# A change to a kernel

A Trainium2 kernel in raw Bass. Each change is traced through the code before it is run; then its result is given, and at the end why.

## The inputs

From the reference program:

~~~python
D_MODEL = 1024
BATCH = 1
SEQ = 1024
DEPTH = 1
DEC_BATCH = 8
DEC_SEQ = 4
PAST_LEN = 2048
PAGE_SIZE = 128
ATT_WIDTH = D_MODEL // 2
CONV_WIDTH = D_MODEL - ATT_WIDTH
DIFF_HEAD_DIM = 64
ATT_V_DIM = 2 * DIFF_HEAD_DIM
N_ATT_HEADS = ATT_WIDTH // ATT_V_DIM
IN_COLS = 3 * ATT_WIDTH + 2 * CONV_WIDTH
CONV_K = 31
N_BUCKETS = 32
MAX_DISTANCE = 128
N_MEM = 256
N_X_HEADS = 4
X_HEAD_DIM = D_MODEL // N_X_HEADS
D_FF = ((8 * D_MODEL + 3 * 256 - 1) // (3 * 256)) * 256
Q_BLOCK = 128
RMS_EPS = 1e-6
LN_EPS = 1e-5
ATT_SCALE = DIFF_HEAD_DIM ** -0.5
X_SCALE = X_HEAD_DIM ** -0.5
kernel_name = "hymba_diffattn_conformer_step"
~~~

The reference program's inputs, by name, type and shape:

~~~text
x_prompt: float32 [1, 1024, 1024]
x_sample: float32 [8, 4, 1024]
mem_prompt: float32 [1, 256, 1024]
cache_k: float32 [1, 160, 128, 4, 128]
cache_v: float32 [1, 160, 128, 4, 128]
state_conv: float32 [1, 8, 30, 512]
cache_mem_k: float32 [1, 8, 256, 4, 256]
cache_mem_v: float32 [1, 8, 256, 4, 256]
page_table: int32 [8, 16]
rel_bias_table: float32 [32, 4]
norm_mix_pre: float32 [1, 1024]
norm_mix_post: float32 [1, 1024]
w_in: float32 [1, 1024, 2560]
lambda_q1: float32 [1, 64]
lambda_k1: float32 [1, 64]
lambda_q2: float32 [1, 64]
lambda_k2: float32 [1, 64]
subln_g: float32 [1, 128]
dw_w: float32 [1, 31, 512]
dw_b: float32 [1, 512]
conv_ln_g: float32 [1, 512]
conv_ln_b: float32 [1, 512]
beta_att: float32 [1, 512]
beta_conv: float32 [1, 512]
w_out: float32 [1, 1024, 1024]
norm_x_pre: float32 [1, 1024]
norm_x_post: float32 [1, 1024]
w_xq: float32 [1, 1024, 1024]
w_xk: float32 [1, 1024, 1024]
w_xv: float32 [1, 1024, 1024]
w_xo: float32 [1, 1024, 1024]
norm_ffn_pre: float32 [1, 1024]
norm_ffn_post: float32 [1, 1024]
w_gate: float32 [1, 1024, 2816]
w_up: float32 [1, 1024, 2816]
w_down: float32 [1, 2816, 1024]
~~~

## The kernel

This version passes the check below. Parts that the changes do not touch are left out, as marked.

~~~python
import math
from contextlib import ExitStack
import numpy as np
import concourse.bass as bass
from concourse import mybir
F32 = mybir.dt.float32
F32R = mybir.dt.float32r
I32 = mybir.dt.int32
ALU = mybir.AluOpType
ACT = mybir.ActivationFunctionType
AX = mybir.AxisListType
ds = bass.ds
P = 128
D = 1024
TP = 1024
DB, DS = 8, 4
TS = DB * DS
T = TP + TS
KT = D // P
CHUNK = T // 3
NH = 4
CT = 4
CK = 31
PAGES = 16
NBUCKET = 32
NMEM = 256
DFF = 2816
QT = TP // P
ROWS = 8
SC = DB * NH * ROWS
SCALE = 64 ** -0.5
XSCALE = 256 ** -0.5
LAM_INIT = 0.8 - 0.6 * math.exp(0.0)
RMS_EPS, LN_EPS = 1e-6, 1e-5
MASKED = -1e30
GROUPS = [8, 8, 6]
PHASES = [("in", 10), ("out", 4), ("mem", 8), ("xq", 4), ("xo", 4),
# ... lines 38 to 44 left out
ALL_TILES = 2 * _n
VROW = {"mix_pre": 0, "mix_post": 8, "x_pre": 16, "x_post": 24, "ffn_pre": 32, "ffn_post": 40,
        "subln": 48, "dw_b": 49, "ln_g": 53, "ln_b": 57, "b_att": 61, "b_conv": 65}
NVEC = 69
# ... lines 49 to 67 left out
def hymba_step(nc, io):
    ctx = ExitStack()
    with ctx:
        def sem(name):
            return ctx.enter_context(nc.semaphore(name))
        base = (nc.sbuf_base + 31) // 32 * 32
        XB = KT * T * 4
        R1, R2A, R2B, R3 = base, base + 2 * XB, base + 3 * XB, base + 4 * XB
        RW = R3 + XB
        RC = RW + 32768
        TB4 = T * 4
        def at(name, shape, dt, off):
            return nc.alloc_sbuf_tensor_at(name, shape, dt, offset=off)
        XH = at("XH", [P, KT, T], F32R, R1)
        XL = at("XL", [P, KT, T], F32R, R1 + XB)
        H = at("H", [P, KT, T], F32, R2A)
        QK = at("QK", [P, KT, T], F32, R2A)
        Y = at("Y", [P, KT, T], F32, R3)
        HH = at("HH", [P, 8, T], F32R, R2A)
        HL = at("HL", [P, 8, T], F32R, R2B)
        RAW = [at(f"RAW{i}", [P, 8, 256], F32, RW + 8192 * i) for i in range(2)]
        WH = [at(f"WH{i}", [P, 8, P], F32R, RW + 16384 + 4096 * i) for i in range(2)]
        WL = [at(f"WL{i}", [P, 8, P], F32R, RW + 24576 + 4096 * i) for i in range(2)]
        IDENT = at("IDENT", [P, P], F32, RC)
        ONES = at("ONES", [P, P], F32, RC + 512)
        VECS = at("VECS", [P, 72], F32, RC + 1024)
        DW = at("DW", [P, 128], F32, RC + 1312)
        SMALL = at("SMALL", [P, 128], F32, RC + 1824)
        BIAST = at("BIAST", [P, NH, 256], F32, RC + 2336)
        TA = at("TA", [P, T], F32, RC + 2336)
        TB = at("TB", [P, T], F32, RC + 2336 + TB4)
        SB15 = at("SB15", [P, NH, 2, DS], F32, RC + 6432)
        NB = at("NB", [TS, DS, NH], F32, RC + 6560)
        KTOK = at("KTOK", [P, QT, P], F32, RC + 6656)
        SNEW = at("SNEW", [TS, SC], F32, RC + 6656)
        DG = at("DG", [P, 2, P], F32, RC + 6656 + 1024)
        PM = at("PM", [P, SC], F32, RC + 6656 + 2048)
        MB = at("MB", [P, SC], F32, RC + 6656 + 3072)
        VROWS = at("VROWS", [NVEC, P], F32, R1)
        DWROWS = at("DWROWS", [CK * CT, P], F32, R1 + 512)
        LROWS = at("LROWS", [1, 4, 64], F32, R1 + 1024)
        TAB = at("TAB", [NBUCKET + 1, NH], F32, R1 + 2048)
        HOT = at("HOT", [NBUCKET + 1, 1024], F32, R1 + 2304)
        BVEC = at("BVEC", [NH, 384], F32, R1 + 6400)
        STATE = at("STATE", [120, 2, 512], F32, R1 + 8192)
        XIN = [at(f"XIN{i}", [P, D], F32, R3 + 4096 * i) for i in range(4)]
        XSIN = at("XSIN", [TS, D], F32, R3 + 16384)
        GP = at("GP", [P, CT, CK - 1 + TP], F32, R2B)
        GS = at("GS", [P, CT, DB, CK - 1 + DS], F32, R2B + 16864)
        ST = [at(f"ST{i}", [P, T], F32, R2B + 21216 + TB4 * i) for i in range(2)]
        KNEW = at("KNEW", [TS, 512], F32, R2B + 21216 + 2 * TB4)
        VNEW = at("VNEW", [TS, 512], F32, R2B + 21216 + 2 * TB4 + 2048)
        VTOK = at("VTOK", [P, QT, 512], F32, R3)
        CY = at("CY", [P, CT, T], F32, R3 + 16384)
        PT = at("PT", [P, P], I32, R2B + 21216 + 2 * TB4)[64:65, :]
        OTHER = at("OTHER", [TS, DB], F32, RC + 1824 + 352)
        VS = at("VS", [P, NH, TS], F32, R3 + 33280)
        OSB = at("OSB", [P, P], F32, R3 + 33280)
        PG = at("PG", [P, PAGES, 512], F32, R1)
        SALL = at("SALL", [P, DB, PAGES * NH * ROWS], F32, R1 + 32768)
        CNEW = at("CNEW", [P, CT, TS], F32, R1 + 36864)
        CTOK = at("CTOK", [TS, 2, 512], F32, R1 + 32768)
        KTS = [at(f"KTS{i}", [P, 512], F32, R1 + 49152 + 2048 * i) for i in range(2)]
        PB = [at("PB0", [P, 2, TP], F32, R1 + 53248), at("PB1", [P, 2, TP], F32, R2B + 21216)]
        WT = at("WT", [P, QT, P], F32, R1 + 61440)
        QZ = at("QZ", [P, 2, P], F32, R1 + 65536)
        QB = at("QB", [P, DB, NH, ROWS], F32, R1 + 66560)
        def norm_scratch(tag, off, off2):
            t = [at(f"{tag}{i}", [P, T], F32, off + TB4 * i) for i in range(4)]
            u = [at(f"{tag}t{i}", [P, T], F32, off2 + TB4 * i) for i in range(2)]
            return t + u
        N0 = [None] + [at(f"N0{i}", [P, T], F32, R3 + 20480 + TB4 * i) for i in range(3)] \
            + [at(f"N0t{i}", [P, T], F32, R2B + 21216 + TB4 * i) for i in range(2)]
        NM = norm_scratch("NM", R2B + 16384, RC + 2336)
        MG = [at(f"MG{i}", [P, T], F32, R2B + 21216 + TB4 * i) for i in range(2)] \
            + [at(f"MGt{i}", [P, T], F32, RC + 2336 + TB4 * i) for i in range(2)]
        MRAW = at("MRAW", [P, 2, D], F32, R2B + 8192)
        KMT = at("KMT", [P, KT, NMEM], F32, R2B)
        VM = at("VM", [P, 2, D], F32, R2B + 8192)
        MH = at("MH", [P, KT, NMEM], F32R, R1)
        ML = at("ML", [P, KT, NMEM], F32R, R1 + 8192)
        VMT = at("VMT", [P, KT, NMEM], F32, R1 + 16384)
        KMTOK = at("KMTOK", [P, 2, D], F32, R1 + 24576)
        CKV = [at(f"CKV{i}", [P, 2, D], F32, R1 + 8192 * i) for i in range(2)]
        Q2S = [at(f"Q2S{i}", [P, KT, P], F32, R1 + 16384 + 4096 * i) for i in range(2)]
        XP = [at(f"XP{i}", [P, NH, NMEM], F32, R1 + 24576 + 4096 * i) for i in range(2)]
        XPT = [at(f"XPT{i}", [P, 8, P], F32, R1 + 32768 + 4096 * i) for i in range(2)]
        CKT = [at(f"CKT{i}", [P, 2, NMEM], F32, R1 + 40960 + 2048 * i) for i in range(2)]
        XS = at("XS", [P, DB, 2, NH, DS], F32, R1 + 45056)
        XPM = at("XPM", [P, P], F32, R1 + 46080)
        XDG = at("XDG", [P, P], F32, R1 + 46592)
        XMB = at("XMB", [P, P], F32, R1 + 47104)
        XRD = at("XRD", [P, P], F32, R1 + 47616)
        HST = [at(f"HST{i}", [P, KT, P], F32, R1 + 4096 * i) for i in range(2)]
        OUTS = [at(f"OUTS{i}", [P, D], F32, R1 + 8192 + 4096 * i) for i in range(2)]
        PS = ctx.enter_context(nc.psum_tensor("PS", [P, 8, 512], F32))
        PSF = PS[:, :, :].rearrange("p b n -> p (b n)")
        hD = nc.dram_tensor("h_spill", (P, KT * T), F32, kind="Internal").ap()
        bD = nc.dram_tensor("bias_rows", (NH, P, 384), F32, kind="Internal").ap()
        EPS, LEPS = SMALL[:, 0:1], SMALL[:, 1:2]
        NLAM = SMALL[:, 2:3]
        LAMW = SMALL[0:1, 4:12]
        GATT = SMALL[:, 12:16]
        MX2 = [SMALL[:, 20 + 2 * i:22 + 2 * i] for i in range(2)]
        NMX2 = [SMALL[:, 24 + 2 * i:26 + 2 * i] for i in range(2)]
        SUM2 = [SMALL[:, 28 + 2 * i:30 + 2 * i] for i in range(2)]
        RS2 = [SMALL[:, 32 + 2 * i:34 + 2 * i] for i in range(2)]
        RAT = [SMALL[:, 36 + i:37 + i] for i in range(2)]
        MXS = SMALL[:, 40:42]
        XMX = [SMALL[:, 44 + 4 * i:48 + 4 * i] for i in range(2)]
        XNM = [SMALL[:, 52 + 4 * i:56 + 4 * i] for i in range(2)]
        XSUM = [SMALL[:, 60 + 4 * i:64 + 4 * i] for i in range(2)]
        XRS = [SMALL[:, 68 + 4 * i:72 + 4 * i] for i in range(2)]
        XMXS = SMALL[:, 76:77]
        def vec(name, i=0):
            c = VROW[name] + i
            return VECS[:, c:c + 1]
        def bc3(ps_first):
            return PS[:, ps_first:ps_first + 3, 0:CHUNK]
        def tok3(ap):
            return ap.rearrange("p (c n) -> p c n", c=3)
# ... lines 189 to 193 left out
        AHEAD_RAW, AHEAD = 4, 2
# ... lines 195 to 211 left out
        def norm_sems(tag):
            steps = ([] if tag == "mix" else ["y_summed", "y_root", "y_inverse", "y_scaled", "h_new"]) \
                + ([] if tag == "end" else ["squared", "summed", "root", "inverse", "scaled"])
            return {n: sem(f"{tag}_{n}") for n in steps}
# ... lines 216 to 218 left out
        IN = {"mix": 0, "out": KT, "x": 2 * KT, "xo": 3 * KT, "ffn": 4 * KT}
        OF = {"mix": n_mix, "x": n_x, "ffn": n_ffn}
# ... lines 221 to 238 left out
        qk_done = sem("qk_done")
        biased = sem("biased")
        maxed = sem("maxed")
        negmax = sem("negmax")
        p_done = sem("p_done")
# ... lines 244 to 246 left out
        w_turned = sem("w_turned")
        wt_ok = sem("wt_ok")
        pv_done = sem("pv_done")
        o_ok = sem("o_ok")
        o_turned = sem("o_turned")
        att_ok = sem("att_ok")
        k_turned = sem("k_turned")
        k_taken = sem("k_taken")
        s_done = sem("s_done")
        s_taken = sem("s_taken")
# ... lines 257 to 268 left out
        YN = {"out": 0, "xo": KT, "d2": 2 * KT}
# ... lines 270 to 301 left out
        SET_BVEC, SET_ALL = 7, 12
        SM_SUB = 9
        DEC_ALL = 8
        MG_H = 9
        MG_DONE = MG_H + 3 * NH
        XSM_ALL = 9
        STORED_MIXER, OUT_STORES = 6, 7
        @block.sync
        def _(sp):
            def pair_in(p, slot, halves, first=False):
                if not first:
                    sp.wait_ge(split_done, 2 * p - 2 + AHEAD_RAW)
                for dst, src in halves:
                    sp.dma_start(dst, src).then_inc(raw_landed[slot], 16)
            def columns(w, slot, col):
                rows = w.rearrange("(k p) n -> p k n", p=P)
                kt = w.shape[0] // P
                return [(RAW[slot][:, a:b, :], rows[:, a:b, ds(col, 256)])
                        for a, b in ((0, kt // 2), (kt // 2, kt))]
            def two(w, slot, col0, w1, col1):
                return [(RAW[slot][:, :, 128 * n:128 * n + 128],
                         x.rearrange("(k p) n -> p k n", p=P)[:, :, ds(c, 128)])
                        for n, (x, c) in enumerate(((w, col0), (w1, col1)))]
            def stream(w, name, col=0):
                with sp.Fori(0, PAIRS[name] // 2) as i:
                    for s in range(2):
                        pair_in(PAIR0[name] + 2 * i + s, s, columns(w, s, col + 512 * i + 256 * s))
# ... lines 329 to 332 left out
            GA, GG = 3 * 512, 4 * 512
# ... lines 334 to 349 left out
            def page_in(cache, b, j):
                page = sp.value_load(PT[:, ds(PAGES * b + j, 1)], min_val=0, max_val=n_pages - 1)
                src = cache[0].rearrange("n s h d -> n s (h d)")[ds(page, 1), :, :].rearrange("n s d -> (n s) d")
                sp.dma_start(PG[:, j, :], src).then_inc(pg_in[j], 16)
# ... lines 354 to 389 left out
        def _(pool):
            def store(dst, src, s=outs):
                pool.dma_start(dst, src).then_inc(s, 16)
# ... lines 393 to 438 left out
            with pool.Fori(0, NH) as h:
                for qb in range(QT):
                    pool.wait_ge(qk_done, QT * h + qb)
# ... lines 442 to 448 left out
            pool.dma_start(MRAW[:, :, :], io["mem_prompt"][0].rearrange("(i p) d -> p i d", p=P))\
                .then_inc(mem_in, 16)
            def residual(norm, first=False):
                if first:
                    pool.wait_ge(h_back, 16)
                for k in range(KT):
                    pool.wait_ge(norm["y_scaled"], k + 1)
                    pool.tensor_tensor(H[:, k, :], H[:, k, :], Y[:, k, :], ALU.add).then_inc(norm["h_new"], 1)
# ... lines 457 to 492 left out
        def _(act):
            def copy(dst, src, **kw):
                return act.activation(dst, src, ACT.Copy, **kw)
            def load(dst, src, s=rows_in):
                act.dma_start(dst, src).then_inc(s, 16)
# ... lines 498 to 514 left out
            act.wait_ge(set_v, 3)
            act.activation(LAMW[:, 2:4], LAMW[:, 0:2], ACT.Exp).then_inc(set_a, 1)
            with act.Fori(0, 2) as i:
                for j in range(4):
# ... lines 519 to 521 left out
            act.wait_ge(x_turned, QT + 1)
            copy(H[:, :, TP:T], PS[:, 0, 0:KT * TS].rearrange("p (k t) -> p k t", t=TS)).then_inc(x_taken_a, 1)
            def root(dst, src, s, width=D, eps=EPS):
                act.activation(dst, src, ACT.Sqrt, scale=1.0 / width, bias=eps).then_inc(s, 1)
            def pre_norm(norm, scratch, joined=True):
                r, sq, pr = scratch[1], scratch[2:4], scratch[4:6]
                for k in range(KT):
# ... lines 529 to 538 left out
            def post_norm(norm, scratch):
                act.wait_ge(norm["y_summed"], 1)
                root(tok3(scratch[0][:, :]), bc3(0), norm["y_root"])
# ... lines 542 to 587 left out
            def att_slot(h, qb, key_pages, batch):
                s = QT * h + qb
                n = P * (qb + 1)
                r = qb % 2
                act.wait_ge(negmax, s + 1)
                if key_pages:
                    half_pages(batch, qb, 0, 4)
                for m in range(2):
                    act.activation(PB[r][:, m, 0:n], PSF[:, TP * m:TP * m + n], ACT.Exp, bias=NMX2[r][:, m:m + 1],
                                   scale=SCALE, accum_out=SUM2[r][:, m:m + 1]).then_inc(p_done, 1)
                if key_pages:
                    half_pages(batch, qb, 4, 8)
                groups = [(0, min(4, qb + 1))] + ([(4, qb + 1)] if qb >= 4 else [])
                g0 = 12 * h + (qb if qb < 4 else 4 + 2 * (qb - 4))
                for g, (a, b) in enumerate(groups):
                    act.wait_ge(w_turned, g0 + g + 1)
                    if g == 0:
                        act.wait_ge(pv_done, s)
                    copy(WT[:, a:b, :].rearrange("p a t -> p (a t)"), PS[:, 4, 0:P * (b - a)]).then_inc(wt_ok, 1)
                act.wait_ge(pv_done, s + 1)
                act.wait_ge(rsum, s + 1)
                act.wait_ge(o_turned, s)
                copy(OSB[:, :], PS[:, 5, 0:P], scale=RS2[r][:, 0:1]).then_inc(o_ok, 1)
            def half_pages(batch, qb, a, b):
                for j in range(a, b):
                    act.wait_ge(k_turned, PAGES * batch + 8 * (qb % 2) + j + 1)
                    copy(KTS[j % 2][:, :], PS[:, 6, :]).then_inc(k_taken, 1)
            with act.Fori(0, 2) as i:
                for qb in range(QT):
                    att_slot(i, qb, True, 4 * i + qb // 2)
            act.wait_ge(sm_p, 3)
            copy(MB[:, :], PS[:, 6, 0:SC]).then_inc(sm_a, 1)
            act.wait_ge(sm_v, SM_SUB)
            act.activation(SALL[:, :, :], SALL[:, :, :], ACT.Exp, scale=SCALE).then_inc(sm_a, 1)
            act.activation(SNEW[:, :], SNEW[:, :], ACT.Exp, scale=SCALE).then_inc(sm_a, 1)
            with act.Fori(2, NH) as h:
                for qb in range(QT):
                    att_slot(h, qb, False, None)
# ... lines 626 to 636 left out
            for h in range(NH):
                act.wait_ge(dec_v, DEC_ALL)
                act.wait_ge(att_ok, NH * QT)
                if h >= 2:
                    act.wait_ge(mg_p, 1 + CT + h - 1)
# ... lines 642 to 650 left out
            def take_y(name):
                t1 = TILE0[name]
                with act.Fori(0, KT // 2) as i:
                    for s in range(2):
                        n = 2 * i + s
                        act.wait_ge(y_added, YN[name] + n)
                        act.wait_ge(tile_done, t1 + n + 1 + AHEAD)
                        act.activation(tok3(TA[:, :]), bc3(3 * s), ACT.Square).then_inc(y_squared, 1)
                        copy(tok3(Y[:, ds(n, 1), :].rearrange("p a t -> p (a t)")), bc3(3 * s)).then_inc(psum_free, 1)
# ... lines 660 to 666 left out
            def mem_tile(i, s, dst):
                act.wait_ge(tile_done, t1 + i + s + 1 + AHEAD)
                copy(dst, PS[:, 3 * s, 0:NMEM]).then_inc(psum_free, 1)
# ... lines 670 to 746 left out
        def _(dve):
            def split_at(t_base, i4, v):
                slot = (v // 2) % 2
                t = t_base + 4 * i4 + v
                raw = RAW[slot][:, :, P * (v % 2):P * (v % 2) + P]
                dve.wait_ge(raw_landed[slot], 32 * (t_base // 4 + v // 4 + 1) + 32 * i4)
                dve.wait_ge(tile_done, t + 1)
                dve.tensor_copy(WH[v % 2][:, :, :], raw).then_inc(hi_done, 1)
                dve.wait_ge(hi_done, t + 1)
                dve.tensor_tensor(WL[v % 2][:, :, :], raw, WH[v % 2][:, :, :].bitcast(F32), ALU.subtract)\
                    .then_inc(split_done, 1)
# ... lines 758 to 796 left out
                def low(k):
                    dve.wait_ge(in_hi, first + k + 1)
                    dve.tensor_tensor(XL[:, k, :], pr[k % 2][:, :], XH[:, k, :].bitcast(F32), ALU.subtract)\
                        .then_inc(in_lo, 1)
# ... lines 801 to 808 left out
            def post_norm(norm, scratch, gain):
                r = scratch[0]
                dve.wait_ge(norm["y_root"], 1)
                dve.reciprocal(r[:, :], r[:, :]).then_inc(norm["y_inverse"], 1)
                dve.wait_ge(norm["y_inverse"], 1)
                for k in range(KT):
                    dve.scalar_tensor_tensor(out=Y[:, k, :], in0=Y[:, k, :], scalar=vec(gain, k), in1=r[:, :],
                                             op0=ALU.mult, op1=ALU.mult).then_inc(norm["y_scaled"], 1)
# ... lines 817 to 819 left out
            with dve.Fori(0, CT // 2) as i:
                for s in range(2):
# ... lines 822 to 826 left out
                    dve.tensor_tensor(GP[:, ds(pair, 1), CK - 1:CK - 1 + TP].rearrange("p a t -> p (a t)"),
                                      a[:, 0:TP], b[:, 0:TP], ALU.mult).then_inc(glu_done, 1)
                    dve.tensor_tensor(GS[:, ds(pair, 1), :, CK - 1:CK - 1 + DS].rearrange("p a b t -> p (a b) t"),
                                      a[:, TP:T].rearrange("p (b t) -> p b t", t=DS),
                                      b[:, TP:T].rearrange("p (b t) -> p b t", t=DS), ALU.mult).then_inc(glu_done, 1)
            def conv(j):
                dve.wait_ge(conv_step, 8 * j)
                for c in range(CT):
                    w = DW[:, ds(CT * j + c, 1)]
                    dve.scalar_tensor_tensor(out=CY[:, c, 0:TP], in0=GP[:, c, ds(j, TP)], scalar=w,
                                             in1=CY[:, c, 0:TP], op0=ALU.mult, op1=ALU.add).then_inc(conv_step, 1)
                    y = CY[:, c, TP:T].rearrange("p (b t) -> p b t", t=DS)
                    dve.scalar_tensor_tensor(out=y, in0=GS[:, c, :, ds(j, DS)], scalar=w, in1=y,
                                             op0=ALU.mult, op1=ALU.add).then_inc(conv_step, 1)
            dve.wait_ge(ones_ok, 5)
            dve.wait_ge(glu_done, 2 * CT)
            with dve.Fori(0, 3) as i:
                for v in range(4):
                    split_at(8, i, v + 2)
                    for j in range(2):
                        conv(8 * i + 2 * v + j)
            conv(24)
            def att_slot(h, qb):
                s = QT * h + qb
                r = qb % 2
                n = P * (qb + 1)
                near = min(n, 256)
                dve.wait_ge(qk_done, s + 1)
                sc = PSF[:, 0:2 * TP].rearrange("p (m n) -> p m n", m=2)
                bias = BIAST[:, ds(h, 1), 256 - near:256].to_broadcast([P, 2, near])
                dve.tensor_tensor(sc[:, :, n - near:n], sc[:, :, n - near:n], bias, ALU.add).then_inc(biased, 1)
                dve.wait_ge(biased, s + 1)
                dve.tensor_reduce(MX2[r], sc[:, :, 0:n], AX.X, ALU.max).then_inc(maxed, 1)
                dve.wait_ge(maxed, s + 1)
                dve.tensor_scalar(NMX2[r], MX2[r], -SCALE, None, ALU.mult).then_inc(negmax, 1)
                dve.wait_ge(p_done, 2 * s + 2)
                dve.reciprocal(RS2[r], SUM2[r]).then_inc(rsum, 1)
                dve.wait_ge(rsum, s + 1)
                dve.scalar_tensor_tensor(out=RAT[r], in0=SUM2[r][:, 0:1], scalar=NLAM, in1=RS2[r][:, 1:2],
                                         op0=ALU.mult, op1=ALU.mult).then_inc(ratio, 1)
                dve.wait_ge(ratio, s + 1)
                dve.scalar_tensor_tensor(out=PB[r][:, 0, 0:n], in0=PB[r][:, 1, 0:n], scalar=RAT[r],
                                         in1=PB[r][:, 0, 0:n], op0=ALU.mult, op1=ALU.add).then_inc(w_ok, 1)
            def att_out(h, qb):
                s = QT * h + qb
                dve.wait_ge(o_turned, s + 1)
                dve.tensor_copy(QK[:, ds(NH + h, 1), P * qb:P * qb + P].rearrange("p a t -> p (a t)"),
                                PS[:, 5, P:2 * P]).then_inc(att_ok, 1)
            def scores_out(b):
                dve.wait_ge(s_done, PAGES * b + PAGES)
                dve.tensor_copy(SALL[:, ds(b, 1), :].rearrange("p a n -> p (a n)"), PS[:, 7, :]).then_inc(s_taken, 1)
# ... lines 878 to 883 left out
            with dve.Fori(0, 2) as i:
                for qb in range(QT):
                    att_slot(i, qb)
                    if qb % 2:
                        scores_out(4 * i + qb // 2)
                    if qb in (2, 4, 6):
                        conv(25 + 3 * i + qb // 2 - 1)
                    if qb >= 1:
                        att_out(i, qb - 1)
                att_out(i, QT - 1)
            sn = SNEW[:, :].rearrange("p (b h j q) -> p b h j q", b=DB, h=NH, j=2)
            dve.wait_ge(s_taken, DB)
# ... lines 896 to 898 left out
            sb = SB15[:, :, :, :].rearrange("p h j q -> p (h j q)").unsqueeze(1).to_broadcast([P, DB, NH * ROWS])
            dve.tensor_tensor(last, last, sb, ALU.add).then_inc(sm_v, 1)
            for b in range(DB):
                for j in range(2):
# ... lines 903 to 930 left out
            with dve.Fori(2, NH) as h:
                for qb in range(QT):
                    att_slot(h, qb)
                    if qb >= 1:
                        att_out(h, qb - 1)
                att_out(h, QT - 1)
            dve.wait_ge(sm_p, 5)
            dve.wait_ge(v_used, DB * PAGES)
            dve.wait_ge(dec_v, 1)
            dve.tensor_copy(PM[:, :], PS[:, 7, 0:SC]).then_inc(dec_v, 1)
# ... lines 941 to 951 left out
            for c in range(CT):
                dve.tensor_scalar(CY[:, c, :], CY[:, c, :], vec("dw_b", c), None, ALU.add).then_inc(conv_step, 1)
            dve.wait_ge(mg_p, 1)
            for c in range(CT):
# ... lines 956 to 964 left out
            for h in range(NH):
# ... lines 966 to 968 left out
                dve.scalar_tensor_tensor(out=QK[:, NH + h, :], in0=QK[:, NH + h, :], scalar=GATT[:, h:h + 1],
                                         in1=MG[2 + h % 2][:, :], op0=ALU.mult, op1=ALU.mult).then_inc(mg_v, 1)
                dve.tensor_scalar(CY[:, h, :], CY[:, h, :], vec("b_conv", h), None, ALU.mult).then_inc(mg_v, 1)
            for k in range(KT):
                src = QK[:, NH + k, :] if k < NH else CY[:, k - NH, :]
                dve.wait_ge(in_hi, IN["out"] + k + 1)
                dve.tensor_tensor(XL[:, k, :], src, XH[:, k, :].bitcast(F32), ALU.subtract).then_inc(in_lo, 1)
            def add_y(name, last=False, accumulate=False):
                t1 = TILE0[name]
                dve.memset(TB[:, :], 0.0).then_inc(squares_zero, 1)
                dve.wait_ge(squares_zero, YN[name] // KT + 1)
                def tile(i, v, ahead):
                    if ahead:
                        split_at(t1, i, v + 2)
                    n = 4 * i + v
                    if accumulate:
                        dst = Y[:, ds(n, 1), :].rearrange("p a t -> p (a t)") if not isinstance(n, int) else Y[:, n, :]
                        dve.wait_ge(tile_done, t1 + n + 1 + AHEAD)
                        dve.tensor_tensor(tok3(dst), bc3(3 * (v % 2)), tok3(dst), ALU.add).then_inc(psum_free, 1)
                    dve.wait_ge(y_squared, YN[name] + n + 1)
                    dve.wait_ge(y_added, YN[name] + n)
                    dve.tensor_tensor(TB[:, :], TB[:, :], TA[:, :], ALU.add).then_inc(y_added, 1)
# ... lines 991 to 1063 left out
                def hidden(i, s, n0):
                    f = 2 * i + s
                    split_at(t1, i, 2 * s + 2)
                    split_at(t1, i, 2 * s + 3)
                    dve.wait_ge(psum_free, t1 + 2 * f + 1 + AHEAD)
                    dve.wait_ge(tile_done, t1 + 2 * f + 2 + AHEAD)
                    dve.wait_ge(hid_lo, n0 + f)
                    dve.tensor_tensor(tok3(TB[:, :]), bc3(3), tok3(TA[:, :]), ALU.mult).then_inc(psum_free, 1)
                    dve.wait_ge(hid_hi, n0 + f + 1)
                    dve.tensor_tensor(HL[:, ds(f, 1), :].rearrange("p a t -> p (a t)"), TB[:, :],
                                      HH[:, ds(f, 1), :].rearrange("p a t -> p (a t)").bitcast(F32),
                                      ALU.subtract).then_inc(hid_lo, 1)
# ... lines 1076 to 1105 left out
        def _(pe):
            pe.sem_inc(tile_done, AHEAD)
            def turn(dst, src):
                k = src.shape[0]
                return pe.transpose(dst, src, IDENT[0:k, 0:k])
            def tile(t, u, xh, xl, kt=KT, chunks=3, width=CHUNK):
                pe.wait_ge(split_done, t + 1 + AHEAD_RAW)
                pe.wait_ge(psum_free, t + 1)
                for c in range(chunks):
                    cols = slice(width * c, width * c + width)
                    out = PS[:, 3 * u + c, 0:width]
                    for k in range(kt):
                        pe.matmul(out, WH[u][:, k, :], xh[:, k, cols], start=(k == 0), stop=False)
                        pe.matmul(out, WH[u][:, k, :], xl[:, k, cols], start=False, stop=False)
                        mm = pe.matmul(out, WL[u][:, k, :], xh[:, k, cols], start=False, stop=(k == kt - 1))
                mm.then_inc(tile_done, 1)
            def project(name, xh, xl, **kw):
                with pe.Fori(0, PAIRS[name]) as i:
                    for u in range(2):
                        tile(TILE0[name] + 2 * i + u, u, xh, xl, **kw)
# ... lines 1126 to 1132 left out
            for q in range(DS):
                pe.matmul(PS[:, 5, NH * q:NH * q + NH], HOT[:, 384 + P * q:512 + P * q], TAB[:, :],
                          start=True, stop=True)
                pe.matmul(PS[0:TS, 5, 16 + NH * q:16 + NH * q + NH], HOT[:, 896 + TS * q:896 + TS * q + TS], TAB[:, :],
                          start=True, stop=True)
            pe.matmul(PS[:, 5, 32:33], ONES[0:1, :], LAMW[:, 5:6], start=True, stop=True).then_inc(set_pe, 1)
            pe.wait_ge(state_in, 32)
            for a in range(2):
# ... lines 1141 to 1157 left out
            def sum_over_channels(first, src, start, stop):
                for c in range(3):
                    mm = pe.matmul(PS[:, first + c, 0:CHUNK], ONES[:, :], src[:, CHUNK * c:CHUNK * c + CHUNK],
                                   start=start, stop=stop)
                return mm
            def pre_norm(norm, scratch):
                pe.wait_ge(x_taken_v, QT)
                for k in range(KT):
                    pe.wait_ge(norm["squared"], k + 1)
                    sum_over_channels(3, scratch[2 + k % 2], k == 0, k == KT - 1).then_inc(norm["summed"], 1)
            def ready(name):
                pe.wait_ge(in_hi, IN[name] + KT)
                pe.wait_ge(in_lo, IN[name] + KT)
# ... lines 1171 to 1204 left out
            def scores(h, qb):
                s = QT * h + qb
                n = P * (qb + 1)
                pe.wait_ge(qz_ok, 2 * s + 2)
                pe.wait_ge(p_done, 2 * s)
                for m in range(2):
                    for a in range(0, n, 512):
                        w = min(512, n - a)
                        x = pe.matmul(PS[:, 2 * m + a // 512, 0:w], QZ[:, m, :],
                                      QK[:, ds(h, 1), a:a + w].rearrange("p a t -> p (a t)"), start=True, stop=True)
                x.then_inc(qk_done, 1)
            def weigh(h, qb):
                s = QT * h + qb
                r = qb % 2
                groups = [(0, min(4, qb + 1))] + ([(4, qb + 1)] if qb >= 4 else [])
                g0 = 12 * h + (qb if qb < 4 else 4 + 2 * (qb - 4))
                pe.wait_ge(w_ok, s + 1)
                for g, (a, b) in enumerate(groups):
                    pe.wait_ge(wt_ok, g0 + g)
                    for k in range(a, b):
                        x = turn(PS[:, 4, P * (k - a):P * (k - a) + P], PB[r][:, 0, P * k:P * k + P])
                    x.then_inc(w_turned, 1)
                pe.wait_ge(att_ok, s)
                pe.wait_ge(wt_ok, g0 + len(groups))
                for k in range(qb + 1):
                    x = pe.matmul(PS[:, 5, 0:P], WT[:, k, :], VTOK[:, k, ds(P * h, P)], start=(k == 0), stop=(k == qb))
                x.then_inc(pv_done, 1)
            def turn_out(h, qb):
                pe.wait_ge(o_ok, QT * h + qb + 1)
                turn(PS[:, 5, P:2 * P], OSB[:, :]).then_inc(o_turned, 1)
            def page_scores(b, half, j):
                r = 8 * half + j
                n = PAGES * b + r
                pe.wait_ge(k_taken, n + 1)
                if r == 0:
                    pe.wait_ge(s_taken, b)
                for h in range(NH):
                    x = pe.matmul(PS[:, 7, 32 * r + ROWS * h:32 * r + ROWS * h + ROWS], KTS[j % 2][:, P * h:P * h + P],
                                  QB[:, ds(b, 1), h, :].rearrange("p a r -> p (a r)"), start=True, stop=True)
                x.then_inc(s_done, 1)
            def key_pages(b, half):
                for j in range(8):
                    r = 8 * half + j
                    n = PAGES * b + r
                    pe.wait_ge(pg_in[r], 16 * b + 16)
                    pe.wait_ge(k_taken, n)
                    for h in range(NH):
                        x = turn(PS[:, 6, P * h:P * h + P], PG[:, r, P * h:P * h + P])
                    x.then_inc(k_turned, 1)
                    if j:
                        page_scores(b, half, j - 1)
                page_scores(b, half, 7)
            with pe.Fori(0, 2) as i:
                for qb in range(QT):
                    scores(i, qb)
                    if qb:
                        turn_out(i, qb - 1)
                    key_pages(4 * i + qb // 2, qb % 2)
                    weigh(i, qb)
                turn_out(i, QT - 1)
            pe.wait_ge(sm_v, 5)
            pe.wait_ge(k_taken, DB * PAGES)
            for a in range(2):
                x = turn(PS[:, 6, P * a:P * a + P], PM[:, P * a:P * a + P])
# ... lines 1269 to 1273 left out
            pe.wait_ge(sm_v, 11)
            pe.matmul(PS[:, 6, 0:SC], ONES[:, :], PM[:, :], start=True, stop=True).then_inc(sm_p, 1)
            def value_pages(b, half):
                for j in range(8):
                    r = 8 * half + j
                    pe.wait_ge(pg_in[r], 16 * DB + 16 * b + 16)
                    for h in range(NH):
                        x = pe.matmul(PS[:, 7, ds(32 * b + ROWS * h, ROWS)], PG[:, r, P * h:P * h + P],
                                      SALL[:, ds(b, 1), 32 * r + ROWS * h:32 * r + ROWS * h + ROWS]
                                      .rearrange("p a r -> p (a r)"),
                                      start=(r == 0 and h == 0), stop=(r == PAGES - 1), skip_group_check=True)
                    x.then_inc(v_used, 1)
            with pe.Fori(2, NH) as h:
                for qb in range(QT):
                    scores(h, qb)
                    if qb:
                        turn_out(h, qb - 1)
                    value_pages(4 * h - 8 + qb // 2, qb % 2)
                    weigh(h, qb)
                turn_out(h, QT - 1)
# ... lines 1294 to 1299 left out
            x.then_inc(sm_p, 1)
            pe.wait_ge(p_done, 2 * NH * QT)
            pe.wait_ge(att_ok, NH * QT)
            for c in range(CT):
                pe.wait_ge(conv_step, 8 * CK + c + 1)
# ... lines 1305 to 1309 left out
            for h in range(NH):
                pe.wait_ge(mg_a, 2 * CT + 1 + 2 * h + 1)
                sum_over_channels(3 * (h % 2), MG[h % 2], True, True).then_inc(mg_p, 1)
            ready("out")
            project("out", XH, XL)
            def post_norm(norm, name):
                pe.wait_ge(y_added, YN[name] + KT)
                sum_over_channels(0, TB, True, True).then_inc(norm["y_summed"], 1)
            pe.wait_ge(mem_in, 16)
            for k in range(KT):
# ... lines 1320 to 1421 left out
_INS = ["x_prompt", "x_sample", "mem_prompt", "cache_k", "cache_v", "state_conv", "cache_mem_k", "cache_mem_v",
# ... lines 1423 to 1426 left out
_OUTS = [("y_prompt", (1, TP, D)), ("y_sample", (DB, DS, D)), ("k_prompt", (1, 1, TP, NH, P)),
# ... lines 1428 to 1430 left out
def kernel(**inputs):
# ... lines 1432 to 1436 left out
    for name in _INS + ["hot", "other"]:
        a = {"hot": hot, "other": other}[name] if name in ("hot", "other") else np.ascontiguousarray(inputs[name])
        arrays[f"in_{name}"] = a
        io[name] = nc.dram_tensor(f"in_{name}", a.shape, mybir.dt.from_np(a.dtype), kind="ExternalInput").ap()
    for name, shape in _OUTS:
        io[name] = nc.dram_tensor(f"out_{name}", shape, F32, kind="ExternalOutput").ap()
# ... lines 1443 to 1446 left out
~~~

## The check

Each version is built for the chip and then run in the instruction-level simulator with its race detector on. The run must end, and the outputs must be finite and agree with the reference within bounds. A version can fail by a data race, a semaphore race, a deadlock, NaN or inf, wrong values, a read of memory that it has not written, or a refusal by the build. The simulator fills memory that was never written with NaN and refuses most reads of bytes that still belong to an earlier tile.

## Change 1, to the kernel above

~~~diff
--- before.py
+++ after.py
@@ -184,6 +184,12 @@
             return VECS[:, c:c + 1]
         def bc3(ps_first):
             return PS[:, ps_first:ps_first + 3, 0:CHUNK]
+        def slot(h, qb):
+            return QT * h + QT - 1 - qb
+        def groups(qb):
+            return [(0, min(4, qb + 1))] + ([(4, qb + 1)] if qb >= 4 else [])
+        def group0(h, qb):
+            return 12 * h + (2 * (QT - 1 - qb) if qb >= 4 else 8 + 3 - qb)
         def tok3(ap):
             return ap.rearrange("p (c n) -> p c n", c=3)
         raw_landed = [sem(f"raw_landed{i}") for i in range(2)]
@@ -437,8 +443,8 @@
                 q = QK[rows, NH:2 * NH, TP:T].rearrange("p h (b t) -> p b h t", t=DS)
                 pool.tensor_copy(QB[rows, :, :, DS * j:DS * j + DS], q).then_inc(qb_ok, 1)
             with pool.Fori(0, NH) as h:
-                for qb in range(QT):
-                    pool.wait_ge(qk_done, QT * h + qb)
+                for qb in reversed(range(QT)):
+                    pool.wait_ge(qk_done, slot(h, qb))
                     for j in range(2):
                         rows = slice(64 * j, 64 * j + 64)
                         pool.tensor_copy(QZ[rows, j, :], QK[rows, ds(h + NH, 1), P * qb:P * qb + P]
@@ -585,44 +591,50 @@
             act.wait_ge(conv_turned, 1)
             copy(CTOK[0:CK - 1, 0, :], PS[0:CK - 1, 6, :]).then_inc(conv_taken, 1)
             copy(CTOK[:, 1, :], PS[0:TS, 7, :]).then_inc(conv_taken, 1)
-            def att_slot(h, qb, key_pages, batch):
-                s = QT * h + qb
+            def att_exp(h, qb, m):
+                r = qb % 2
                 n = P * (qb + 1)
-                r = qb % 2
-                act.wait_ge(negmax, s + 1)
-                if key_pages:
-                    half_pages(batch, qb, 0, 4)
-                for m in range(2):
-                    act.activation(PB[r][:, m, 0:n], PSF[:, TP * m:TP * m + n], ACT.Exp, bias=NMX2[r][:, m:m + 1],
-                                   scale=SCALE, accum_out=SUM2[r][:, m:m + 1]).then_inc(p_done, 1)
-                if key_pages:
-                    half_pages(batch, qb, 4, 8)
-                groups = [(0, min(4, qb + 1))] + ([(4, qb + 1)] if qb >= 4 else [])
-                g0 = 12 * h + (qb if qb < 4 else 4 + 2 * (qb - 4))
-                for g, (a, b) in enumerate(groups):
-                    act.wait_ge(w_turned, g0 + g + 1)
+                act.wait_ge(negmax, slot(h, qb) + 1)
+                act.activation(PB[r][:, m, 0:n], PSF[:, TP * m:TP * m + n], ACT.Exp, bias=NMX2[r][:, m:m + 1],
+                               scale=SCALE, accum_out=SUM2[r][:, m:m + 1]).then_inc(p_done, 1)
+            def att_take(h, qb):
+                s = slot(h, qb)
+                for g, (a, b) in enumerate(groups(qb)):
+                    act.wait_ge(w_turned, group0(h, qb) + g + 1)
                     if g == 0:
                         act.wait_ge(pv_done, s)
                     copy(WT[:, a:b, :].rearrange("p a t -> p (a t)"), PS[:, 4, 0:P * (b - a)]).then_inc(wt_ok, 1)
                 act.wait_ge(pv_done, s + 1)
                 act.wait_ge(rsum, s + 1)
                 act.wait_ge(o_turned, s)
-                copy(OSB[:, :], PS[:, 5, 0:P], scale=RS2[r][:, 0:1]).then_inc(o_ok, 1)
-            def half_pages(batch, qb, a, b):
+                copy(OSB[:, :], PS[:, 5, 0:P], scale=RS2[qb % 2][:, 0:1]).then_inc(o_ok, 1)
+            def half_pages(batch, half, a, b):
                 for j in range(a, b):
-                    act.wait_ge(k_turned, PAGES * batch + 8 * (qb % 2) + j + 1)
-                    copy(KTS[j % 2][:, :], PS[:, 6, :]).then_inc(k_taken, 1)
+                    act.wait_ge(k_turned, PAGES * batch + 8 * half + j + 1)
+                    copy(KTS[j % 2][:, :], PS[:, 6 + j % 2, :]).then_inc(k_taken, 1)
             with act.Fori(0, 2) as i:
-                for qb in range(QT):
-                    att_slot(i, qb, True, 4 * i + qb // 2)
+                for qb in reversed(range(QT)):
+                    e = QT - 1 - qb
+                    if e:
+                        att_take(i, qb + 1)
+                    half_pages(4 * i + e // 2, e % 2, 0, 3)
+                    att_exp(i, qb, 0)
+                    half_pages(4 * i + e // 2, e % 2, 3, 5)
+                    att_exp(i, qb, 1)
+                    half_pages(4 * i + e // 2, e % 2, 5, 8)
+                att_take(i, 0)
             act.wait_ge(sm_p, 3)
             copy(MB[:, :], PS[:, 6, 0:SC]).then_inc(sm_a, 1)
             act.wait_ge(sm_v, SM_SUB)
             act.activation(SALL[:, :, :], SALL[:, :, :], ACT.Exp, scale=SCALE).then_inc(sm_a, 1)
             act.activation(SNEW[:, :], SNEW[:, :], ACT.Exp, scale=SCALE).then_inc(sm_a, 1)
             with act.Fori(2, NH) as h:
-                for qb in range(QT):
-                    att_slot(h, qb, False, None)
+                for qb in reversed(range(QT)):
+                    if qb < QT - 1:
+                        att_take(h, qb + 1)
+                    for m in range(2):
+                        att_exp(h, qb, m)
+                att_take(h, 0)
             for c in range(CT):
                 act.wait_ge(mg_v, c + 1)
                 if c >= 2:
@@ -843,11 +855,11 @@
             with dve.Fori(0, 3) as i:
                 for v in range(4):
                     split_at(8, i, v + 2)
-                    for j in range(2):
-                        conv(8 * i + 2 * v + j)
-            conv(24)
-            def att_slot(h, qb):
-                s = QT * h + qb
+                    if v == 0:
+                        conv(5 * i)
+                    conv(5 * i + v + 1)
+            def att_slot(h, qb, tap=None):
+                s = slot(h, qb)
                 r = qb % 2
                 n = P * (qb + 1)
                 near = min(n, 256)
@@ -859,6 +871,8 @@
                 dve.tensor_reduce(MX2[r], sc[:, :, 0:n], AX.X, ALU.max).then_inc(maxed, 1)
                 dve.wait_ge(maxed, s + 1)
                 dve.tensor_scalar(NMX2[r], MX2[r], -SCALE, None, ALU.mult).then_inc(negmax, 1)
+                if tap is not None:
+                    conv(tap)
                 dve.wait_ge(p_done, 2 * s + 2)
                 dve.reciprocal(RS2[r], SUM2[r]).then_inc(rsum, 1)
                 dve.wait_ge(rsum, s + 1)
@@ -868,13 +882,14 @@
                 dve.scalar_tensor_tensor(out=PB[r][:, 0, 0:n], in0=PB[r][:, 1, 0:n], scalar=RAT[r],
                                          in1=PB[r][:, 0, 0:n], op0=ALU.mult, op1=ALU.add).then_inc(w_ok, 1)
             def att_out(h, qb):
-                s = QT * h + qb
+                s = slot(h, qb)
                 dve.wait_ge(o_turned, s + 1)
                 dve.tensor_copy(QK[:, ds(NH + h, 1), P * qb:P * qb + P].rearrange("p a t -> p (a t)"),
-                                PS[:, 5, P:2 * P]).then_inc(att_ok, 1)
-            def scores_out(b):
-                dve.wait_ge(s_done, PAGES * b + PAGES)
-                dve.tensor_copy(SALL[:, ds(b, 1), :].rearrange("p a n -> p (a n)"), PS[:, 7, :]).then_inc(s_taken, 1)
+                                PS[:, 4, 0:P]).then_inc(att_ok, 1)
+            def scores_out(b, half):
+                dve.wait_ge(s_done, PAGES * b + 8 * half + 8)
+                dve.tensor_copy(SALL[:, ds(b, 1), 256 * half:256 * half + 256].rearrange("p a n -> p (a n)"),
+                                PS[:, 5, 256:512]).then_inc(s_taken, 1)
             dve.wait_ge(snew_pe, 1)
             dve.wait_ge(ktok_out, 16 * NH)
             dve.tensor_copy(SNEW[:, :].rearrange("p (b h r) -> p h b r", b=DB, h=NH),
@@ -882,17 +897,15 @@
             dve.wait_ge(bias_in, 16)
             dve.wait_ge(outs, 16 * STORED_MIXER)
             with dve.Fori(0, 2) as i:
-                for qb in range(QT):
-                    att_slot(i, qb)
-                    if qb % 2:
-                        scores_out(4 * i + qb // 2)
-                    if qb in (2, 4, 6):
-                        conv(25 + 3 * i + qb // 2 - 1)
-                    if qb >= 1:
-                        att_out(i, qb - 1)
-                att_out(i, QT - 1)
+                for qb in reversed(range(QT)):
+                    e = QT - 1 - qb
+                    att_slot(i, qb, 15 + QT * i + e)
+                    if e:
+                        att_out(i, qb + 1)
+                    scores_out(4 * i + e // 2, e % 2)
+                att_out(i, 0)
             sn = SNEW[:, :].rearrange("p (b h j q) -> p b h j q", b=DB, h=NH, j=2)
-            dve.wait_ge(s_taken, DB)
+            dve.wait_ge(s_taken, 2 * DB)
             dve.wait_ge(sm_v, 1)
             sall = SALL[:, :, :].rearrange("p b (g c) -> p b g c", g=PAGES)
             last = SALL[:, :, (PAGES - 1) * NH * ROWS:PAGES * NH * ROWS]
@@ -929,11 +942,11 @@
             dve.wait_ge(sm_p, 4)
             dve.reciprocal(MB[:, :], PS[:, 6, 0:SC]).then_inc(dec_v, 1)
             with dve.Fori(2, NH) as h:
-                for qb in range(QT):
+                for qb in reversed(range(QT)):
                     att_slot(h, qb)
-                    if qb >= 1:
-                        att_out(h, qb - 1)
-                att_out(h, QT - 1)
+                    if qb < QT - 1:
+                        att_out(h, qb + 1)
+                att_out(h, 0)
             dve.wait_ge(sm_p, 5)
             dve.wait_ge(v_used, DB * PAGES)
             dve.wait_ge(dec_v, 1)
@@ -1203,7 +1216,7 @@
             pe.wait_ge(conv_taken, 2)
             pe.wait_ge(sm_v, 1)
             def scores(h, qb):
-                s = QT * h + qb
+                s = slot(h, qb)
                 n = P * (qb + 1)
                 pe.wait_ge(qz_ok, 2 * s + 2)
                 pe.wait_ge(p_done, 2 * s)
@@ -1213,55 +1226,66 @@
                         x = pe.matmul(PS[:, 2 * m + a // 512, 0:w], QZ[:, m, :],
                                       QK[:, ds(h, 1), a:a + w].rearrange("p a t -> p (a t)"), start=True, stop=True)
                 x.then_inc(qk_done, 1)
-            def weigh(h, qb):
-                s = QT * h + qb
-                r = qb % 2
-                groups = [(0, min(4, qb + 1))] + ([(4, qb + 1)] if qb >= 4 else [])
-                g0 = 12 * h + (qb if qb < 4 else 4 + 2 * (qb - 4))
+            def weigh(h, qb, pages_read=None):
+                s = slot(h, qb)
+                g0 = group0(h, qb)
                 pe.wait_ge(w_ok, s + 1)
-                for g, (a, b) in enumerate(groups):
+                pe.wait_ge(att_ok, s)
+                def turn_group(g, a, b):
                     pe.wait_ge(wt_ok, g0 + g)
                     for k in range(a, b):
-                        x = turn(PS[:, 4, P * (k - a):P * (k - a) + P], PB[r][:, 0, P * k:P * k + P])
+                        x = turn(PS[:, 4, P * (k - a):P * (k - a) + P], PB[qb % 2][:, 0, P * k:P * k + P])
                     x.then_inc(w_turned, 1)
-                pe.wait_ge(att_ok, s)
-                pe.wait_ge(wt_ok, g0 + len(groups))
-                for k in range(qb + 1):
-                    x = pe.matmul(PS[:, 5, 0:P], WT[:, k, :], VTOK[:, k, ds(P * h, P)], start=(k == 0), stop=(k == qb))
+                def values(g, a, b):
+                    pe.wait_ge(wt_ok, g0 + g + 1)
+                    for k in range(a, b):
+                        x = pe.matmul(PS[:, 5, 0:P], WT[:, k, :], VTOK[:, k, ds(P * h, P)],
+                                      start=(k == 0), stop=(k == qb))
+                    return x
+                parts = groups(qb)
+                turn_group(0, *parts[0])
+                if pages_read is not None:
+                    pe.wait_ge(s_taken, pages_read)
+                if len(parts) > 1:
+                    turn_group(1, *parts[1])
+                for g, (a, b) in enumerate(parts):
+                    x = values(g, a, b)
                 x.then_inc(pv_done, 1)
             def turn_out(h, qb):
-                pe.wait_ge(o_ok, QT * h + qb + 1)
-                turn(PS[:, 5, P:2 * P], OSB[:, :]).then_inc(o_turned, 1)
+                pe.wait_ge(o_ok, slot(h, qb) + 1)
+                turn(PS[:, 4, 0:P], OSB[:, :]).then_inc(o_turned, 1)
             def page_scores(b, half, j):
-                r = 8 * half + j
-                n = PAGES * b + r
+                n = PAGES * b + 8 * half + j
                 pe.wait_ge(k_taken, n + 1)
-                if r == 0:
-                    pe.wait_ge(s_taken, b)
                 for h in range(NH):
-                    x = pe.matmul(PS[:, 7, 32 * r + ROWS * h:32 * r + ROWS * h + ROWS], KTS[j % 2][:, P * h:P * h + P],
+                    x = pe.matmul(PS[:, 5, 256 + 32 * j + ROWS * h:256 + 32 * j + ROWS * h + ROWS],
+                                  KTS[j % 2][:, P * h:P * h + P],
                                   QB[:, ds(b, 1), h, :].rearrange("p a r -> p (a r)"), start=True, stop=True)
                 x.then_inc(s_done, 1)
-            def key_pages(b, half):
+            def key_pages(b, half, last):
                 for j in range(8):
                     r = 8 * half + j
                     n = PAGES * b + r
                     pe.wait_ge(pg_in[r], 16 * b + 16)
-                    pe.wait_ge(k_taken, n)
+                    if j:
+                        pe.wait_ge(k_taken, n - 1)
                     for h in range(NH):
-                        x = turn(PS[:, 6, P * h:P * h + P], PG[:, r, P * h:P * h + P])
+                        x = turn(PS[:, 6 + j % 2, P * h:P * h + P], PG[:, r, P * h:P * h + P])
                     x.then_inc(k_turned, 1)
+                    if j == 0 and last is not None:
+                        turn_out(*last)
                     if j:
                         page_scores(b, half, j - 1)
                 page_scores(b, half, 7)
             with pe.Fori(0, 2) as i:
-                for qb in range(QT):
+                for qb in reversed(range(QT)):
+                    e = QT - 1 - qb
                     scores(i, qb)
-                    if qb:
-                        turn_out(i, qb - 1)
-                    key_pages(4 * i + qb // 2, qb % 2)
-                    weigh(i, qb)
-                turn_out(i, QT - 1)
+                    if e:
+                        weigh(i, qb + 1, slot(i, qb))
+                    key_pages(4 * i + e // 2, e % 2, (i, qb + 1) if e else None)
+                weigh(i, 0, QT * i + QT)
+                turn_out(i, 0)
             pe.wait_ge(sm_v, 5)
             pe.wait_ge(k_taken, DB * PAGES)
             for a in range(2):
@@ -1284,13 +1308,16 @@
                                       start=(r == 0 and h == 0), stop=(r == PAGES - 1), skip_group_check=True)
                     x.then_inc(v_used, 1)
             with pe.Fori(2, NH) as h:
-                for qb in range(QT):
+                for qb in reversed(range(QT)):
+                    e = QT - 1 - qb
                     scores(h, qb)
-                    if qb:
-                        turn_out(h, qb - 1)
-                    value_pages(4 * h - 8 + qb // 2, qb % 2)
-                    weigh(h, qb)
-                turn_out(h, QT - 1)
+                    if e:
+                        weigh(h, qb + 1)
+                    value_pages(4 * h - 8 + e // 2, e % 2)
+                    if e:
+                        turn_out(h, qb + 1)
+                weigh(h, 0)
+                turn_out(h, 0)
             pe.wait_ge(dec_v, 1)
             for h in range(NH):
                 x = pe.matmul(PS[:, 6, 0:SC].rearrange("p (b h r) -> p b h r", b=DB, h=NH)[:, :, h, :],
~~~

### Trace

**Step 1. Hunks in order.**
- Helpers: `slot(h, qb) = 8h + 7 - qb`, `groups`, `group0`.
- Pool: the `QZ` loop is reversed and waits `qk_done` at `slot`.
- ACT: `att_slot` splits into `att_exp` and `att_take`; pages are copied from bank `6 + j % 2`; the take lags one slot.
- DVE prologue: conv taps redistributed; `att_slot` gains `tap`.
- DVE `att_out` reads bank 4; `scores_out` reads `PS[:, 5, 256:512]` once per half; `s_taken` ends at 16; both loops reversed.
- PE: `weigh` lags one slot and waits `att_ok`, `s_taken`; `turn_out` writes bank 4; page scores go to bank 5; page turns alternate banks 6 and 7.

**Step 2. Counts.** `group0` for qb = 7..0 gives 0, 2, 4, 6, 8, 9, 10, 11; group counts are 2, 2, 2, 2, 1, 1, 1, 1, in total 12 per head. Taps: the prologue gives 0–4, 5–9, 10–14, and `15 + QT * i + e` gives 15–22 and 23–30. That is 31 taps in rising order, so `conv_step >= 8 * j` always holds the previous tap's total. `scores_out` runs 16 times, matching `2 * DB`. Column `256 * half + 32 * j + ROWS * h` equals the `32 * r + ROWS * h` that `value_pages` reads.

**Step 3. Can the first loop lock?** Per slot s:
- PE: scores(s), weigh(s−1), pages(s) with turn_out(s−1) after j = 0.
- ACT: take(s−1), pages 0–2, exp 0, pages 3–4, exp 1, pages 5–7.
- DVE: att_slot(s), att_out(s−1), scores_out(s).

Slot 0: PE raises `qk_done` to 1, DVE gives `negmax` 1 with no page dependency, ACT passes exp 0 and reaches `k_taken` 8, `s_done` reaches 8, `s_taken` 1.
Slot 1: scores needs `p_done >= 2`, met. weigh(0) needs `w_ok >= 1`, `att_ok >= 0`, `s_taken >= 1`, all met by slot 0. ACT's take(0) answers `w_turned` 1 and 2, then `pv_done` 1, and gives `o_ok` 1.
Slot 5: weigh(4) needs `att_ok >= 4`; att_out(3) ran in DVE's trip 4 behind `o_turned` 4, raised in PE's trip 4.
Head end: `weigh(0, 0, 8)` needs `att_ok >= 7` and `s_taken >= 8`, both from DVE's trip 7. The last call asks `s_taken >= 16`, which is reached. Every wait points backwards.

**Step 4. Second loop.** weigh(s−1) needs `att_ok >= s−1`; att_out(s−2) needs `o_turned >= s−1`, raised at the end of PE's previous trip. ACT's take(s−1) needs only PE's weigh(s−1), which needs `w_ok >= s` from DVE's previous trip. The SP waits before `page_in` are left out; `k_turned`, `s_done` and `v_used` keep their totals and page order.

**Step 5. Bank 4, now shared by two uses.** Could `turn_out` overwrite weights that ACT still copies? The last `values` waits `wt_ok >= g0 + g + 1`, and `turn_out` follows it on PE. Could the next `turn_group` collide with DVE's read? `pe.wait_ge(att_ok, s)` now opens `weigh`: for s = 8 it needs 8 copies, slots 0–7 included. `turn_group(1)` waits `wt_ok >= g0 + 1`, the copy of group 0. ACT's reads wait `w_turned`, itself behind `att_ok`, so ACT and DVE never meet there.

**Step 6. Bank 5, values in columns 0–127 and scores in 256–511.** The Trainium skill, "PSUM — Partial Sum Buffer", warns that disjoint columns of one bank still collide, so each pair is tested by bank.
- `values` of slot s−1 against DVE's `scores_out(s−1)`: `pages_read = slot(i, qb) = s`, and `s_taken >= s` counts slots 0..s−1.
- `page_scores` j = 0 against ACT's `OSB` copy: `turn_out` waits `o_ok >= s` at j = 0, and the first `page_scores` is issued at j = 1. At e = 0 of head 1, `turn_out(0, 0)` has waited `o_ok >= 8`.
- `page_scores(s)` against `scores_out(s−1)`: the same `s_taken` wait precedes it.
- ACT's read against DVE's: `pv_done` follows `s_taken`, and `s_done` follows `o_ok`.
- Written-bits: no `start=True` score lies between `k == 0` and `k == qb` of a value group.

Eight pages × four heads × 8 columns fill all 256 columns before `s_done >= 16b + 8·half + 8`. Earlier readers of bank 5 are in left-out lines; the first score stands behind the printed `pe.wait_ge(sm_v, 1)`, `conv_taken` 2 and `k_taken` 1.

**Step 7. Banks 6 and 7, and KTS.** Page n overwrites the bank of page n−2; `k_taken >= n − 1` counts pages 0..n−2. For j = 0 the wait is dropped, but the preceding `page_scores(b, half, 7)` waited `k_taken >= n`. For n = 0 and 1, `pe.wait_ge(conv_taken, 2)` covers the `CTOK` copies from both banks. ACT rewrites `KTS[j % 2]` after `k_turned >= n + 1`; the reader of page n−2 is issued before turn n, and the Trainium skill, "TensorE: Matmul & The Clock Gate", states that matmuls end in program order. After the loop, `pe.wait_ge(k_taken, DB * PAGES)` frees bank 7 before `value_pages`.

**Step 8. The removed `negmax` wait before the first pages.** ACT now writes `KTS` (R1+49152 to 53248) with only `k_turned`. Those bytes belonged to `XL`, read by PE matmuls issued before the turn. `CTOK` and `CNEW` end at R1+37376, below that range. `SALL[0, 0:256]` overlaps `CTOK` and is written one slot earlier, still behind `dve.wait_ge(outs, 16 * STORED_MIXER)`.

**Step 9. Parity buffers.** r runs 1, 0, 1, … and keeps alternating across qb 0 → 7. `PB[1]` is now first: 8192 bytes from R2B+21216, past `GS` (16864 + 4352 = 21216) and below `PT` at +8448; the last readers of its `ST` contents are in left-out lines. exp(s) rewrites `PB[r]` after ACT's take(s−2) waited `w_turned` for its turns. DVE rewrites `RS2[r]` after `p_done >= 2s + 2`; take(s−2) read it earlier in ACT's queue, and `negmax`(s) follows `scores_out(s−1)`, which follows `o_ok >= s − 1`. `NMX2[r]` and `SUM2[r]` are covered by the `p_done`, `ratio` and `negmax` waits. Banks 0–3 keep `p_done >= 2s`.

**Step 10. QK and operands.** att_out(s) overwrites query block qb of row `NH + h`; Pool's copy of that block precedes `qz_ok`, scores(s) and hence `o_turned`. Pool and PE use the same reversed order. New PSUM operands are fp32, within one bank, one PSUM input each. `slot` as a parameter or local in `pair_in`, `columns`, `two` and `split_at` is local to those functions.

**Step 11. Forecast.** No printed access was found unordered, no wait points forward, and the indices agree. The riskiest new access is the value matmul into bank 5 while DVE may read page scores, closed by `pe.wait_ge(s_taken, pages_read)`; next is the score matmul against the `OSB` copy, closed by the `o_ok` wait in `turn_out`. The remaining doubt lies in left-out setup reads of bank 5 and SP's page waits. The version is expected to pass.

Verdict before the run: it passes the check (chance of passing: 85 in 100).

### Result

The version passed the check.

## Why change 1 passed

A near version deadlocked:

~~~text
DeadlockException: Deadlock detected!
simulate(): machine quiescent with 6 timeline(s) still parked — deadlock:
  Core 0: DVE waits for an instruction of its own.
  The program has branches, so an instruction said to be still to come may never run.
  Core 0: DVE is stuck at I-13334 (FusedRegOps, just before kernel.py:848): conv_step (Sem159) is 0 and must be >= 32. DVE I-3842 (TensorScalarPtr, kernel.py:848) would add 1, but comes 1 instruction after this wait, on the same engine; 107 more instructions would add to it.
[cut]
~~~

From that version to this one:

~~~diff
--- before.py
+++ after.py
@@ -857,6 +857,6 @@
                     split_at(8, i, v + 2)
                     if v == 0:
-                        conv(5 * i + 4)
-                    conv(5 * i + v)
+                        conv(5 * i)
+                    conv(5 * i + v + 1)
             def att_slot(h, qb, tap=None):
                 s = slot(h, qb)
~~~

The tightest spot is the redistribution of the conv taps in DVE's prologue. The rule comes from the code: `conv(j)` opens with `dve.wait_ge(conv_step, 8 * j)`, and each call adds 8 (4 channels × 2 instructions), all on DVE itself. So tap j can start only when j calls precede it in DVE's own stream; the taps must be called as 0, 1, 2, … without a gap.

This version does so: `conv(5 * i)` at `v == 0`, then `conv(5 * i + v + 1)`, gives 0–4, 5–9, 10–14, and `15 + QT * i + e` continues with 15–30.

The near version put `conv(5 * i + 4)` first. At i = 0 that is `conv(4)`, which waits for 8 × 4 = 32 before any tap has run. The message matches: `conv_step` "is 0 and must be >= 32", and the instruction that would add 1 "comes 1 instruction after this wait, on the same engine". The other parked timelines are likely waiting on DVE's later increments; the message is cut there.

The new bank sharing is held by `pe.wait_ge(s_taken, pages_read)`, `pe.wait_ge(att_ok, s)` and the `o_ok` wait in `turn_out`; versions without them were not run.

The trace in hindsight. Step 2 decided the place that the near version broke: "31 taps in rising order", recounted as 15 + 16. Steps 5–7 closed the shared banks. 

Steps 4, 6, 8 and 9 rested partly on left-out lines: SP's waits before `page_in`, the earlier readers of bank 5, the last readers of `XL` and `ST`. Step 9's chain for `RS2[r]` through `scores_out` covers the first loop alone; in the second loop `att_out`'s `o_turned` wait, behind `o_ok`, orders it. Step 11 ranked bank 5 as riskiest and did not name the self-wait in `conv`. The pass settles the left-out doubts for the simulator, nothing for the chip.

To carry over. When calls to a helper that waits on its own engine's counter (`conv_step >= 8 * j`) are redistributed across loops, list the indices in issue order and check that each wait equals the increments issued before it; a complete set of indices in the wrong order still hangs.
